# A change to a kernel

A Trainium2 kernel in raw Bass. Each change is traced through the code before it is run; then its result is given, and at the end why.

## The inputs

From the reference program:

~~~python
D_MODEL = 1024
BATCH = 1
SEQ = 1024
DEPTH = 2
HEAD_DIM = 64
POOL_WIDTH = D_MODEL // 4
POOL_WINDOWS = (2, 4, 8, 16)
N_POOL_GROUPS = len(POOL_WINDOWS)
POOL_GC = POOL_WIDTH // N_POOL_GROUPS
ATTN_WIDTH = D_MODEL - POOL_WIDTH
N_ATTN_HEADS = ATTN_WIDTH // HEAD_DIM
DIL_PATTERNS = ((128, 1), (512, 4), (2048, 16))
HEADS_PER_PATTERN = N_ATTN_HEADS // len(DIL_PATTERNS)
ROT_DIM = HEAD_DIM // 4
ROPE_THETA = 500000.0
BLK = 128
D_FF = 4 * D_MODEL
PLE_DIM = 256
EPS = 1e-6
DEPTH_2 = 1
ATT_HEAD_DIM = 64
D_ATT = D_MODEL // 2
N_ATT_HEADS = D_ATT // ATT_HEAD_DIM
D_CONV = D_MODEL // 2
N_CONV_GROUPS = 8
CONV_WIDTH = 31
Q_BLOCK = 128
LN_EPS = 1e-5
GATE_INIT_STD = 0.02
DEEPNORM_ALPHA = (2 * DEPTH_2) ** 0.25
DEEPNORM_BETA = (8 * DEPTH_2) ** -0.25
IN_WIDTHS = (D_ATT, D_ATT, D_ATT, D_ATT, D_CONV, D_CONV, D_CONV, D_MODEL, D_MODEL)
D_IN = sum(IN_WIDTHS)
_first_inputs = second_inputs
_narrow_inputs = second_inputs
_drawn_inputs = setup_inputs
def setup_inputs(seed=0):
    out = dict(first_inputs(seed))
    for name, value in second_inputs(seed + 1).items():
        if name != "x":
            out[name + "_2"] = value
    return out
def setup_inputs(seed=0):
    import zlib
    import numpy as np
    out = dict(_drawn_inputs(seed))
    spreads = {}
    factors = {'norm1': 4.762,
     'pool_scale': 5.034,
     'norm3': 200.0,
     'norm2': 8.0,
     'p': 4.289,
     'w_gate': 6.149,
     'w_ple': 4.282}
    for name, (base, spread) in spreads.items():
        noise = np.random.default_rng([zlib.crc32(name.encode()), seed]).standard_normal(out[name].shape)
        drawn = base * np.exp(spread * noise) if base else spread * noise
        out[name] = __import__('jax').numpy.asarray(drawn.astype(out[name].dtype))
    for name, factor in factors.items():
        out[name] = (out[name] * factor).astype(out[name].dtype)
    return out
~~~

## The kernel

This version passes the check below. Parts that the changes do not touch are left out, as marked.

~~~python
import math
import numpy as np
import concourse.bass as bass
from concourse import mybir
F32 = mybir.dt.float32
F32R = mybir.dt.float32r
I32 = mybir.dt.int32
ALU = mybir.AluOpType
ACT = mybir.ActivationFunctionType
P = 128
KC = 8
S = 1024
HALF = 512
ROUND = 12582912.0
TWO_PI = 2.0 * math.pi
PI_A = 6.28125
PI_B = float(np.float32(np.round((TWO_PI - PI_A) * 2 ** 20) / 2 ** 20))
PI_C = float(np.float32(TWO_PI - PI_A - PI_B))
BIG = 1.0e30
W_IN, W_OUT, FFN, GATE = 0, 20, 28, 92
PANELS = 108
BLOCKS = 4
HN1, CAT, HN2, HID, PLE, HN3 = 0, 8, 16, 24, 56, 58
SOURCES = 66
COMBINE = 14
ROTARY_STEPS, FFN_STEPS = 24, 8
STEPS = ROTARY_STEPS + BLOCKS * FFN_STEPS
TABLE_SIN, TABLE_COS = 9, 11
UNITS = 32
GROUPS = 3
GLU, QKV, Z_ATT, G_ATT, Z_CONV, G_CONV, W_OUT2, PANELS2 = 0, 8, 20, 24, 40, 44, 60, 68
XN, ATT, CONV, MERGED = 0, 8, 12, 16
TAPS = 31
LN_MEAN1 = 3
LN_CENTRED1 = LN_MEAN1 + 2
LN_VAR1 = LN_MEAN1 + 5 + 4
LN_SCALED1 = LN_VAR1 + 2
LN_MEAN2 = LN_VAR1 + 5 + 16
# ... lines 39 to 41 left out
SMALL = 11
CAP = 40.0
TILES = [(hd, half, kb, max(0, kb * P - half * HALF)) for hd in range(8) for half in range(2)
         for kb in range(4 * half + 3, -1, -1)]
DIAGONAL = [kb // 4 == half for _, half, kb, _ in TILES]
FIRST = [kb == 4 * half + 3 for _, half, kb, _ in TILES]
LAST = [kb == 0 for _, _, kb, _ in TILES]
GROUP = [2 * hd + half for hd, half, _, _ in TILES]
def in_pattern(x, g):
    if g == 1:
        return x.rearrange("p (n i r) -> p r n i", n=2, i=128, r=4)
    if g == 2:
        return x.rearrange("p (i r) -> p r i", i=64, r=16)
    return x
def like_pattern(x, g):
    if g == 1:
        return x.rearrange("p (r n i) -> p r n i", r=4, n=2, i=128)
    if g == 2:
        return x.rearrange("p (r i) -> p r i", r=16, i=64)
    return x
def has_prev(g, j):
    return (g == 0 and j > 0) or (g == 1 and j % 2 == 1)
def two_blocks(nc, x, p, positions, norm1, w_in, pool_w, pool_scale, w_out, norm2, w_up, w_down,
# ... lines 65 to 67 left out
    DEPTH = norm1.shape[0]
    X = KC
    N1, S1 = X + DEPTH * PANELS, DEPTH * SOURCES
    L1 = DEPTH * 3
    D = x.shape[2]
    SCALE = 64 ** -0.5
    ALPHA = 2 ** 0.25
    cursor = [-(-nc.sbuf_base // 64) * 64]
    def place(name, shape, dt=F32, at=None):
        size = 4 * int(np.prod(shape[1:]))
        offset = cursor[0] if at is None else at
        if at is None:
            cursor[0] += -(-size // 32) * 32
        return nc.alloc_sbuf_tensor_at(name, shape, dt, offset=offset)
    TILE = 4 * S
# ... lines 83 to 85 left out
    P_hi = place("P_hi", [P, KC, S], F32R)
    P_lo = place("P_lo", [P, KC, S], F32R)
    at_Q = cursor[0]
    Q_hi = place("Q_hi", [P, KC, S], F32R)
    Q_lo = place("Q_lo", [P, KC, S], F32R)
# ... lines 91 to 94 left out
    rstd = place("rstd", [P, S])
    at_tmp = cursor[0]
    tmp = place("tmp", [P, S])
# ... lines 98 to 100 left out
    ident = place("ident", [P, P])
# ... lines 102 to 107 left out
    gains = place("gains", [P, 3, KC])
# ... lines 109 to 121 left out
    qk = place("qk", [P, 4, S], at=at_Q)
    v_tok = place("v_tok", [P, 2, 8, P], at=at_Q + 4 * TILE)
    attn = place("attn", [P, 6, S], at=at_Q + 6 * TILE)
    pool_u = place("pool_u", [P, 2, S], at=at_Q + 12 * TILE)
    v_feat = place("v_feat", [P, 2, S], at=at_Q + 14 * TILE)
    mix = place("mix", [P, 2, S], at=at_Q + 14 * TILE)
    rows = place("rows", [P, 6, S], at=at_Q)
    sumsq_Q = place("sumsq_Q", [P, S], at=at_Q + 15 * TILE)
    p_raw = place("p_raw", [P, 8, 256], at=at_Q + 13 * TILE)
    x_raw = place("x_raw", [P, 8, D], at=at_P)
    sumsq_P = place("sumsq_P", [P, S], at=at_P + 15 * TILE)
    pos_int = place("pos_int", [P, S], I32, at=at_Q)
    pos = place("pos", [P, S], at=at_Q + TILE)
    ang = place("ang", [P, S], at=at_Q + 2 * TILE)
    turns = place("turns", [P, S], at=at_Q + 3 * TILE)
    q2 = place("q2", [P, 4, S], at=at_Q)
    k2 = place("k2", [P, 4, S], at=at_Q + 4 * TILE)
    v2 = place("v2", [P, 4, 8, P], at=at_Q + 8 * TILE)
    att2 = place("att2", [P, 4, S], at=at_Q + 12 * TILE)
    branch_hi = place("branch_hi", [P, 4, S], F32R, at=at_Q)
    branch_lo = place("branch_lo", [P, 4, S], F32R, at=at_Q + 4 * TILE)
    merged = place("merged", [P, KC, S], at=at_Q + 8 * TILE)
    merged_lo = place("merged_lo", [P, KC, S], F32R, at=at_Q)
    merged_hi = place("merged_hi", [P, KC, S], F32R, at=at_h)
    conv_in = place("conv_in", [P, 4, S], at=at_h)
    conv_out = place("conv_out", [P, 4, S], at=at_h + 4 * TILE)
    resid = place("resid", [P, KC, S], at=at_Q + 8 * TILE)
    y_out = place("y_out", [P, 8, D], at=at_P)
    soft = place("soft", [P, 4, HALF], at=at_rope)
    stick = place("stick", [P, 2, HALF], at=at_tmp)
    later = place("later", [P, 2, HALF], at=at_rstd)
# ... lines 153 to 157 left out
    ring = [nc.alloc_psum_tensor(f"ring{i}", [P, S], F32) for i in range(2)]
    aux = [nc.alloc_psum_tensor(f"aux{i}", [P, S], F32) for i in range(2)]
    sem = nc.alloc_semaphore
# ... lines 161 to 164 left out
    p_loaded = sem("p_loaded")
    raw_loaded = [sem("raw_loaded0"), sem("raw_loaded1")]
    out_stored = sem("out_stored")
    consts_made = sem("consts_made")
    w_hi_ready = sem("w_hi_ready")
    w_ready = sem("w_ready")
    mix_step = sem("mix_step")
    panel_done = sem("panel_done")
    stat_done = sem("stat_done")
    swapped = sem("swapped")
    v_turned = sem("v_turned")
    scored = sem("scored")
    probs_turned = sem("probs_turned")
    attended = sem("attended")
    rows_turned = sem("rows_turned")
    pooled = sem("pooled")
    weights_spread = sem("weights_spread")
    p_turned = sem("p_turned")
    slot_free = sem("slot_free")
    table_step = sem("table_step")
    dve_step = sem("dve_step")
    summed = sem("summed")
    rstd_ready = sem("rstd_ready")
    rotated = sem("rotated")
    source_ready = sem("source_ready")
    cleared = sem("cleared")
    masked = sem("masked")
    max_ready = sem("max_ready")
    probs_taken = sem("probs_taken")
    dve_weighed = sem("dve_weighed")
    mix_done = sem("mix_done")
    combined = sem("combined")
    gated = sem("gated")
    sin_done = sem("sin_done")
    hi_ready = sem("hi_ready")
# ... lines 200 to 236 left out
    w_up_d = w_up.rearrange("l (k p) f -> l p k f", p=P)
    w_down_d = w_down.rearrange("l (b k p) f -> l b p k f", p=P, k=KC)
    w_gate_d = w_gate.rearrange("l (k p) f -> l p k f", p=P)
    w_ple_d = w_ple.rearrange("l (k p) f -> l p k f", p=P)
    p_d = p.rearrange("l o (t q) c -> l (o q) t c", q=P)
# ... lines 242 to 248 left out
    def _(sp):
        for t in range(8):
            sp.dma_start(x_raw[:, t], x_d[:, t]).then_inc(x_loaded, 16)
        sp.dma_start(pos_int[:], positions.partition_broadcast(P).rearrange("p o s -> p (o s)")).then_inc(const_loaded, 16)
        sp.dma_start(rate[:], rates).then_inc(const_loaded, 16)
        sp.dma_start(final_gain[:], final_norm.rearrange("(k q) -> q k", q=P)).then_inc(const_loaded, 16)
        small_loads = [(bias2[:], b_in_2[0].rearrange("(k q) -> q k", q=P)),
                       (conv_par[:, 0], conv_b_2[0].rearrange("(k q) -> q k", q=P)),
# ... lines 257 to 262 left out
        assert len(small_loads) == SMALL
        def panel(n, slot, src, kc=KC):
            sp.wait_ge(w_ready, n - X + 1)
            sp.dma_start(w_raw[:, slot, 0:kc], src).then_inc(raw_loaded[slot], 16)
        with sp.Fori(0, DEPTH) as l:
            N0 = X + l * PANELS
            sp.wait_ge(summed, l * 24 + 8)
            for i, norm in enumerate((norm1, norm2, norm3)):
                sp.dma_start(gains[:, i], norm[l].rearrange("(k q) -> q k", q=P)).then_inc(gains_loaded, 16)
            sp.dma_start(pool_gain[:], pool_scale[l].rearrange("(k q) -> q k", q=P)).then_inc(gains_loaded, 16)
            sp.wait_ge(consts_made, 1)
            for c in range(2):
                for e in range(2):
                    sp.dma_start(pool_bd[64 * e:64 * e + 64, c, 64 * e:64 * e + 64], pool_w_d[l][c, e]).then_inc(gains_loaded, 16)
            def exchange(f):
                g, i = (f - 2) // 6, (f - 2) % 6
                if f < 2 or i >= 4:
                    return
                if i == 0:
                    sp.wait_ge(slot_free, N0 + f + 1)
                else:
                    sp.wait_ge(rotated, l * 12 + 4 * g + i)
                for lo in (0, 64):
                    sp.dma_start(tmp[lo:lo + 8], qk[lo + 8:lo + 16, i]).then_inc(swapped, 16)
                    sp.dma_start(tmp[lo + 8:lo + 16], qk[lo:lo + 8, i]).then_inc(swapped, 16)
            for f in range(20):
                c = f if f < 2 else 2 + ((f - 2) % 6 // 2) * 6 + (f - 2) // 6 * 2 + f % 2
                panel(N0 + max(f - 1, 0), f % 2, w_in_d[l][:, :, c * P:(c + 1) * P])
                exchange(f - 3)
            for f in range(8):
                panel(N0 + W_OUT + f - 1, f % 2, w_out_d[l][:, :, f * P:(f + 1) * P])
                if f < 3:
                    exchange(W_OUT - 3 + f)
            with sp.Fori(0, BLOCKS) as b:
                for f in range(8):
                    panel(N0 + b * 16 + (FFN + f - 1), f % 2, w_up_d[l][:, :, bass.ds(b * D + f * P, P)])
                for f in range(8):
                    panel(N0 + b * 16 + (FFN + 7 + f), f % 2, w_down_d[l][b][:, :, f * P:(f + 1) * P])
            sp.wait_ge(panel_done, N0 + FFN + 16 * (BLOCKS - 1) + 8)
            sp.dma_start(p_raw[:], p_d[l]).then_inc(p_loaded, 16)
            for f in range(8):
                panel(N0 + GATE + 2 * f - 1, 0, w_gate_d[l][:, :, f * P:(f + 1) * P])
                panel(N0 + GATE + 2 * f, 1, w_ple_d[l][:, :, f * P:(f + 1) * P], 2)
        for dst, src in small_loads:
            sp.dma_start(dst, src).then_inc(small_loaded, 16)
        w_in2_d = w_in_2[0].rearrange("(k q) f -> q k f", q=P)
        w_ap_d = w_att_proj_2[0].rearrange("(k q) f -> q k f", q=P)
        w_cp_d = w_conv_proj_2[0].rearrange("(k q) f -> q k f", q=P)
        w_out2_d = w_out_2[0].rearrange("(k q) f -> q k f", q=P)
        def panel2(m, src, f, kc=KC):
            panel(N1 + m - 1, m % 2, src[:, :, f * P:(f + 1) * P], kc)
        for f in range(4):
            panel2(GLU + 2 * f, w_in2_d, 16 + f)
            panel2(GLU + 2 * f + 1, w_in2_d, 20 + f)
        for f in range(12):
# ... lines 318 to 331 left out
        for f in range(KC):
            sp.wait_ge(y_taken, f + 1)
            sp.dma_start(out_d[:, :, f * P:f * P + P], y_out[:, :, f * P:f * P + P]).then_inc(out_stored, 16)
        sp.wait_ge(out_stored, 16 * KC)
    @block.gpsimd
    def _(pool):
        done, base = 0, 0
        def settled():
            nonlocal done
            done += 1
            pool.wait_ge(mix_step, base + done)
# ... lines 343 to 347 left out
        g.memset(small[:, 0:1], 1e-6).then_inc(consts_made, 1)
        g.memset(ident[:], 0.0).then_inc(mix_step, 1)
        settled()
        g.affine_select(out=ident[:], in_=ident[:], compare_op=ALU.not_equal, fill=1.0, base=0, pattern=[[-1, P]], channel_multiplier=1).then_inc(mix_step, 1)
        settled()
        g.memset(ones[:], 1.0).then_inc(w_ready, 1)
# ... lines 354 to 379 left out
        before = done
        one = ones[:, 0:1].rearrange("p (a b) -> p a b", a=1)
        def split(n, used, nth, slot, kc=KC):
            pool.wait_ge(raw_loaded[slot], nth)
            pool.wait_ge(panel_done, used)
            g.tensor_tensor(w_hi[:, slot, 0:kc], w_raw[:, slot, 0:kc], one.broadcast_to([P, kc, P]), ALU.mult).then_inc(w_hi_ready, 1)
            pool.wait_ge(w_hi_ready, n - X + 1)
            g.tensor_tensor(w_lo[:, slot, 0:kc], w_raw[:, slot, 0:kc], w_hi[:, slot, 0:kc].bitcast(F32), ALU.subtract).then_inc(w_ready, 1)
        MIX = 19
        with pool.Fori(0, DEPTH) as l:
            N0, R0 = X + l * PANELS, l * (PANELS * 8)
            def layer_split(f, b=0, kc=KC):
                split(N0 + b * 16 + f, N0 + b * 16 + max(f - 1, 0), R0 + b * 128 + 16 * (f // 2 + 1), f % 2, kc)
# ... lines 393 to 397 left out
            def window(dst, src, w, part=slice(0, P)):
                g.tensor_tensor(dst[part, 0:w], src[part, 0:w], ones[part, 0:w], ALU.mult).then_inc(mix_step, 1)
                settled()
                g.tensor_tensor(dst[part, w:S], src[part, w:S], src[part, 0:S - w], ALU.add).then_inc(mix_step, 1)
                settled()
# ... lines 403 to 430 left out
        def split2(m, kc=KC):
            split(N1 + m, N1 + m - 1, (N1 - X) * 8 + 16 * (m // 2 + 1), m % 2, kc)
# ... lines 433 to 451 left out
    def _(pe):
        t = nc.tensor
        pe.wait_ge(consts_made, 2)
        def product(slot, src_hi, src_lo, kc, ready):
            for k in range(kc):
                pe.wait_ge(source_ready, ready + k + 1)
                for half in range(2):
                    cols = slice(half * HALF, half * HALF + HALF)
                    o = ring[slot][:, cols]
                    t.matmul(o, w_hi[:, slot, k], src_hi[:, k, cols], start=(k == 0), stop=False)
                    t.matmul(o, w_hi[:, slot, k], src_lo[:, k, cols], start=False, stop=False)
                    mm = t.matmul(o, w_lo[:, slot, k], src_hi[:, k, cols], start=False, stop=(k == kc - 1))
            return mm
        def panel(n, used, slot, src_hi, src_lo, ready, kc=KC):
            pe.wait_ge(w_ready, n - X + 2)
            pe.wait_ge(slot_free, used)
            product(slot, src_hi, src_lo, kc, ready).then_inc(panel_done, 1)
        def sum_squares(sumsq, n_summed):
            pe.wait_ge(summed, n_summed)
            for half in range(2):
                mm = t.matmul(aux[0][:, half * HALF:half * HALF + HALF], ones[:], sumsq[:, half * HALF:half * HALF + HALF], start=True, stop=True)
            mm.then_inc(stat_done, 1)
# ... lines 474 to 481 left out
        with pe.Fori(0, DEPTH) as l:
            N0, S0 = X + l * PANELS, l * SOURCES
            A0 = l * (GROUPS * UNITS)
            def layer_panel(f, src_hi, src_lo, source, b=0, kc=KC):
                panel(N0 + b * 16 + f, N0 + b * 16 + max(f - 1, 0), f % 2, src_hi, src_lo, S0 + (b * 8 if source == HID else 0) + source, kc)
            def turn_v(g, i):
                pe.wait_ge(slot_free, N0 + 2 + 6 * g + 4 + i + 1)
                if g or i:
                    pe.wait_ge(v_taken, l * 6 + 2 * g + i)
                if g:
                    pe.wait_ge(attn_taken, l * (GROUPS * UNITS // 2) + g * UNITS // 2)
                for j in range(8):
                    mm = t.transpose(aux[0][:, j * P:j * P + P], v_feat[:, i, j * P:j * P + P], ident[:])
                mm.then_inc(v_turned, 1)
            def attention(g):
                A = A0 + g * UNITS
# ... lines 498 to 500 left out
                for s in range(UNITS + 3):
# ... lines 502 to 511 left out
                    if 0 <= u < UNITS:
# ... lines 513 to 516 left out
                        for b in range(2 if has_prev(g, j) else 1):
                            mm = t.transpose(ring[1][:, HALF * (u % 2) + b * P:HALF * (u % 2) + b * P + P],
                                             tmp[:, 256 * (u % 2) + b * P:256 * (u % 2) + b * P + P], ident[:])
                        mm.then_inc(probs_turned, 1)
                    u = s - 3
                    if 0 <= u < UNITS:
# ... lines 523 to 530 left out
                        for b, jj in enumerate(blocks):
                            mm = t.matmul(o, v_tok[:, c, jj, rows_], tmp[:, HALF + 256 * (u % 2) + b * P:HALF + 256 * (u % 2) + b * P + P],
                                          start=(b == 0), stop=(b == len(blocks) - 1))
                        mm.then_inc(attended, 1)
            sum_squares(sumsq_P, l * 24 + 8)
            for f in range(2):
# ... lines 537 to 548 left out
            for c in range(2):
                for half in range(2):
                    cols = slice(half * HALF, half * HALF + HALF)
                    mm = t.matmul(ring[c][:, cols], pool_bd[:, c], pool_u[:, c, cols], start=True, stop=True)
                mm.then_inc(pooled, 1)
            for i, where in enumerate((aux[0], aux[1], ring[0], ring[1], aux[0], aux[1])):
                if i == 0:
                    pe.wait_ge(attn_taken, (l + 1) * (GROUPS * UNITS // 2))
                    pe.wait_ge(exped, A0 + GROUPS * UNITS)
                if i in (2, 3):
                    pe.wait_ge(source_ready, S0 + CAT + i - 1)
                if i >= 4:
                    pe.wait_ge(rows_taken, l * 6 + i - 3)
                for j in range(8):
                    mm = t.transpose(where[0:4, j * P:j * P + P], (row_max if i < 3 else row_sum)[:, i % 3, j], ident[:])
                mm.then_inc(rows_turned, 1)
            for i in range(6):
                g = i // 2
                if i == 0:
                    pe.wait_ge(combined, l * COMBINE + COMBINE)
                    pe.wait_ge(rows_taken, (l + 1) * 6)
                if i >= 2:
                    pe.wait_ge(dve_weighed, l * 6 + i - 1)
                for half in range(2):
                    cols = slice(half * HALF, half * HALF + HALF)
                    mm = t.matmul(aux[i % 2][:, cols], head_rows[0:4, i % 2], rows[0:4, g, cols], start=True, stop=True)
                mm.then_inc(weights_spread, 1)
            for f in range(8):
                layer_panel(W_OUT + f, P_hi, P_lo, CAT)
            sum_squares(sumsq_Q, l * 24 + 16)
            with pe.Fori(0, BLOCKS) as b:
                for f in range(8):
                    layer_panel(FFN + f, Q_hi, Q_lo, HN2, b)
                for f in range(8):
                    layer_panel(FFN + 8 + f, P_hi, P_lo, HID, b)
            pe.wait_ge(p_loaded, (l + 1) * 16)
            for c in range(2):
                pe.wait_ge(slot_free, N0 + GATE - 1 + c)
                for b in range(8):
                    mm = t.transpose(ring[c][:, b * P:b * P + P], p_raw[:, b, c * P:c * P + P], ident[:])
                mm.then_inc(p_turned, 1)
            sum_squares(sumsq_Q, l * 24 + 24)
            for f in range(8):
                if f < 2:
                    pe.wait_ge(source_ready, S0 + PLE + 2)
                layer_panel(GATE + 2 * f, Q_hi, Q_lo, HN3)
                layer_panel(GATE + 2 * f + 1, P_hi, P_lo, PLE, kc=2)
        def panel2(m, src_hi, src_lo, source, kc=KC):
            panel(N1 + m, N1 + m - 1, m % 2, src_hi, src_lo, S1 + source, kc)
        sum_squares(sumsq_P, 8 + 24 * DEPTH)
        for m in range(QKV):
            panel2(m, P_hi, P_lo, XN)
        def turn_v2(i):
            pe.wait_ge(slot_free, N1 + QKV + 8 + i + 1)
            if i >= 1:
                pe.wait_ge(v2_taken, i)
            for j in range(8):
                mm = t.transpose(aux[0][:, j * P:j * P + P], v2_feat[:, j * P:j * P + P], ident[:])
            mm.then_inc(v2_turned, 1)
        for i in range(12):
            panel2(QKV + i, P_hi, P_lo, XN)
# ... lines 610 to 614 left out
        def z_bank(i, col):
            return ring[i % 4 // 2][:, HALF * (i % 2) + col:HALF * (i % 2) + HALF]
        for s in range(len(TILES) + 3):
# ... lines 618 to 626 left out
            if 0 <= i < len(TILES):
# ... lines 628 to 633 left out
                if not FIRST[i]:
                    pe.wait_ge(z_later, sum(not x for x in LAST[:i]))
                    before = TILES[i - 1][3]
                    mm = t.matmul(z_bank(i, before), neg_ones[:], later[:, i % 2, before:], start=False, stop=True, skip_group_check=True)
                mm.then_inc(z_summed, 1)
            i = s - 3
            if 0 <= i < len(TILES):
# ... lines 641 to 650 left out
        def ln_sum(src, n):
            pe.wait_ge(ln_step, n)
            for half in range(2):
                mm = t.matmul(aux[1][:, half * HALF:half * HALF + HALF], ones[:], src[:, half * HALF:half * HALF + HALF], start=True, stop=True)
            mm.then_inc(ln_summed, 1)
        for f in range(4):
            panel2(Z_ATT + f, P_hi, P_lo, XN)
# ... lines 658 to 681 left out
    def _(act):
# ... lines 683 to 687 left out
        def square(k, read, n_summed):
            act.wait_ge(*read)
            if n_summed is not None:
                act.wait_ge(summed, n_summed)
            a.activation(aux[1][:], h[:, k], ACT.Square).then_inc(squared, 1)
        def root(n_stat, n_rstd):
            act.wait_ge(stat_done, n_stat)
            a.activation(rstd[:], aux[0][:], ACT.Sqrt, scale=1.0 / D, bias=small[:, 0:1]).then_inc(root_done, 1)
        for k in range(KC):
            square(k, (slot_free, k + 1), k or None)
        with act.Fori(0, DEPTH) as l:
            N0, S0 = X + l * PANELS, l * SOURCES
            A0 = l * (GROUPS * UNITS)
            def scaled(dst, gain):
                for k in range(KC):
                    a.activation(dst[:, k], h[:, k], ACT.Copy, scale=gain[:, k:k + 1]).then_inc(hi_ready, 1)
            act.wait_ge(gains_loaded, (l + 1) * (16 * 8))
            act.wait_ge(panel_done, N0)
            root(l * 3 + 1, l * 3)
            scaled(P_hi, gains[:, 0])
            for g in range(GROUPS):
                for i in range(2):
                    act.wait_ge(v_turned, l * 6 + 2 * g + i + 1)
                    if i == 0 and g > 0:
                        act.wait_ge(attended, A0 + g * UNITS)
                    a.activation(v_tok[:, i].rearrange("p j c -> p (j c)"), aux[0][:], ACT.Copy).then_inc(v_taken, 1)
                A = A0 + g * UNITS
                def take_outputs(pair):
# ... lines 716 to 725 left out
                    if g == 2:
                        src = src.rearrange("p (r i) -> p r i", r=2)
                    a.activation(dst, src, ACT.Copy).then_inc(attn_taken, 1)
                for u in range(UNITS):
                    c, j, e = u // 16, u // 2 % 8, u % 2
# ... lines 731 to 738 left out
                take_outputs(15)
            act.wait_ge(panel_done, N0 + 20)
            for c in range(2):
                act.wait_ge(pooled, l * 2 + c + 1)
                a.activation(P_hi[:, c], ring[c][:], ACT.Copy, scale=pool_gain[:, c:c + 1]).then_inc(hi_ready, 1)
            for i, where in enumerate((aux[0], aux[1], ring[0], ring[1], aux[0], aux[1])):
                act.wait_ge(rows_turned, l * 6 + i + 1)
                g = i % 3
                src, dst = where[0:4, :], rows[0:4, i]
                src = like_pattern(src, g)
                a.activation(in_pattern(dst, g), src, ACT.Copy).then_inc(rows_taken, 1)
            for g in range(GROUPS):
                act.wait_ge(combined, l * COMBINE + 2 + g + 1)
                a.activation(rows[0:4, g], rows[0:4, g], ACT.Exp, scale=SCALE).then_inc(shares_exped, 1)
            for i in range(6):
                act.wait_ge(dve_weighed, l * 6 + i + 1)
                a.activation(P_hi[:, 2 + i], attn[:, i], ACT.Copy).then_inc(hi_ready, 1)
            for f in range(8):
                square(f, (slot_free, N0 + W_OUT + f + 1), l * 24 + 8 + f)
            act.wait_ge(rstd_ready, l * 3 + 1)
            act.wait_ge(weights_spread, (l + 1) * 6)
            root(l * 3 + 2, l * 3 + 1)
            scaled(Q_hi, gains[:, 1])
            def hidden(b, f):
                act.wait_ge(dve_step, l * STEPS + ROTARY_STEPS + b * FFN_STEPS + f + 1)
                act.wait_ge(panel_done, N0 + b * 16 + (FFN + f + 1))
                a.activation(P_hi[:, f], tmp[:], ACT.Copy).then_inc(hi_ready, 1)
            with act.Fori(0, BLOCKS) as b:
                for f in range(8):
                    hidden(b, f)
            for f in range(8):
                square(f, (slot_free, N0 + GATE - 8 + f + 1), l * 24 + 16 + f)
            for c in range(2):
                act.wait_ge(p_turned, l * 2 + c + 1)
                a.activation(P_hi[:, c], ring[c][:], ACT.Copy).then_inc(hi_ready, 1)
            root(l * 3 + 3, l * 3 + 2)
            scaled(Q_hi, gains[:, 2])
            for f in range(8):
                act.wait_ge(slot_free, N0 + GATE + 2 * f + 1)
                a.activation(tmp[:], tmp[:], ACT.Sigmoid).then_inc(sigmoided, 1)
                square(f, (gated, l * 8 + f + 1), l * 24 + 24 + f)
        act.wait_ge(gated, 8 * DEPTH)
        act.wait_ge(panel_done, N1)
        root(L1 + 1, L1)
        for k in range(KC):
            act.wait_ge(normed, k + 1)
            a.activation(P_hi[:, k], h[:, k], ACT.Copy).then_inc(hi_ready, 1)
        def gate(m, col, func):
            act.wait_ge(slot_free, N1 + m)
            act.wait_ge(panel_done, N1 + m + 1)
            a.activation(tmp[:], ring[m % 2][:], func, bias=bias2[:, col:col + 1]).then_inc(slot_free, 1)
        act.wait_ge(small_loaded, 16 * SMALL)
        for f in range(4):
            m = GLU + 2 * f + 1
            act.wait_ge(panel_done, N1 + m + 1)
            act.wait_ge(slot_free, N1 + m - 1)
            a.activation(tmp[:], ring[1][:], ACT.Sigmoid, bias=bias2[:, 20 + f:21 + f]).then_inc(glued, 1)
        for i in range(4):
            act.wait_ge(v2_turned, i + 1)
            a.activation(v2[:, i].rearrange("p j c -> p (j c)"), aux[0][:], ACT.Copy).then_inc(v2_taken, 1)
        def z_cols(i):
            return slice(HALF * (i % 2) + TILES[i][3], HALF * (i % 2) + HALF)
        a.preload_act_table_set("natural_log_exp_and_others")
        for s in range(len(TILES) + 4):
# ... lines 803 to 816 left out
            if 0 <= i < len(TILES) and LAST[i]:
# ... lines 818 to 820 left out
                a.activation(att2[e, hd // 2, half * HALF:half * HALF + HALF], aux[0][e, HALF * (G % 2):HALF * (G % 2) + HALF], ACT.Copy)\
                    .then_inc(z_taken, 1)
        def branch_high(f, source):
            act.wait_ge(branched, (f + 1) if source == ATT else 4 + f + 1)
            a.activation(branch_hi[:, f], (att2 if source == ATT else conv_out)[:, f], ACT.Copy).then_inc(hi_ready, 1)
        for f in range(4):
            gate(Z_ATT + f, 12 + f, ACT.Silu)
            branch_high(f, ATT)
        def ln_square(k, src, n):
            act.wait_ge(ln_step, n)
            a.activation(aux[1][:], src, ACT.Square).then_inc(ln_squared, 1)
        def ln_deviation(n, width):
            act.wait_ge(ln_summed, n)
            a.activation(rstd[:], aux[1][:], ACT.Sqrt, scale=1.0 / width, bias=small[:, 3:4]).then_inc(ln_root, 1)
        for f in range(8):
            gate(G_ATT + 2 * f, 28 + f, ACT.Sigmoid)
# ... lines 837 to 850 left out
        for k in range(KC):
            act.wait_ge(merging, k + 1)
            a.activation(merged_hi[:, k], merged[:, k], ACT.Copy).then_inc(hi_ready, 1)
        for k in range(KC):
            ln_square(k, resid[:, k], LN_CENTRED2 + (7 + k if k else 0))
        ln_deviation(4, D)
        for k in range(KC):
            act.wait_ge(ln_step, LN_SCALED2 + k)
            a.activation(resid[:, k], resid[:, k], ACT.Identity, scale=out_par[:, 1, k:k + 1], bias=out_par[:, 2, k:k + 1]).then_inc(ln_silued, 1)
    @block.vector
    def _(dve):
        v = nc.vector
        at_table = 0
        def table_settled():
            nonlocal at_table
            at_table += 1
            dve.wait_ge(table_step, at_table)
        v.memset(tmp[:], 0.0).then_inc(table_step, 1)
        table_settled()
        dve.wait_ge(const_loaded, 16 * 3)
# ... lines 871 to 889 left out
        def take_y(k):
            dve.wait_ge(y_turned, k + 1)
            v.tensor_copy(y_out[:, :, k * P:k * P + P], ring[k % 2][:].rearrange("p (b c) -> p b c", b=8)).then_inc(y_taken, 1)
        def add_squares(sumsq, f, n_squared, n_summed):
            dve.wait_ge(squared, n_squared)
            if f == 0:
                v.tensor_copy(sumsq[:], aux[1][:]).then_inc(summed, 1)
            else:
                dve.wait_ge(summed, n_summed)
                v.tensor_tensor(sumsq[:], aux[1][:], sumsq[:], ALU.add).then_inc(summed, 1)
        for k in range(KC):
            dve.wait_ge(panel_done, k + 1)
            v.tensor_copy(h[:, k], ring[k % 2][:]).then_inc(slot_free, 1)
            if k >= 1:
                add_squares(sumsq_P, k - 1, k, k - 1)
        add_squares(sumsq_P, 7, 8, 7)
        dve.wait_ge(sin_done, 2)
        dve.wait_ge(slot_free, KC)
        with dve.Fori(0, DEPTH) as l:
            N0, S0 = X + l * PANELS, l * SOURCES
            A0 = l * (GROUPS * UNITS)
            rotary = 0
            def low_parts(hi, lo, gain, source, stat):
                for k in range(KC):
                    dve.wait_ge(hi_ready, S0 + source + k + 1)
                    if k == KC - 1:
                        dve.wait_ge(stat_done, stat)
                    v.scalar_tensor_tensor(lo[:, k], h[:, k], gain[:, k:k + 1], hi[:, k].bitcast(F32), ALU.mult, ALU.subtract)\
                        .then_inc(source_ready, 1)
            def invert_rms(n):
                dve.wait_ge(root_done, n)
                v.reciprocal(rstd[:], rstd[:]).then_inc(rstd_ready, 1)
            def low_part(lo, hi, src, source):
                dve.wait_ge(hi_ready, S0 + source + 1)
                v.tensor_tensor(lo, src, hi.bitcast(F32), ALU.subtract).then_inc(source_ready, 1)
            dve.wait_ge(gains_loaded, (l + 1) * (16 * 8))
            dve.wait_ge(panel_done, N0)
            dve.wait_ge(summed, l * 24 + 8)
            low_parts(P_hi, P_lo, gains[:, 0], HN1, l * 3 + 1)
            invert_rms(l * 3 + 1)
            for f in range(2):
                dve.wait_ge(rstd_ready, l * 3 + 1)
                dve.wait_ge(panel_done, N0 + f + 1)
                v.tensor_tensor(pool_u[:, f], ring[f][:], rstd[:], ALU.mult).then_inc(slot_free, 1)
            for g in range(GROUPS):
                if g == 1:
                    dve.wait_ge(mix_done, l + 1)
                for i in range(6):
                    n = 2 + 6 * g + i
                    dve.wait_ge(panel_done, N0 + n + 1)
                    dst = qk[:, i] if i < 4 else v_feat[:, i - 4]
                    v.tensor_tensor(like_pattern(dst, g), in_pattern(ring[n % 2][:], g), in_pattern(rstd[:], g), ALU.mult)\
                        .then_inc(slot_free, 1)
                    if 1 <= i <= 4:
# ... lines 944 to 950 left out
                        dve.wait_ge(dve_step, l * STEPS + rotary)
                        v.tensor_tensor(qk[:, c], qk[:, c], tmp[:], ALU.add).then_inc(rotated, 1)
                A = A0 + g * UNITS
                dve.wait_ge(rotated, l * 12 + 4 * g + 4)
                def take_probs(u):
                    n = 2 * P if has_prev(g, u // 2 % 8) else P
                    dve.wait_ge(probs_turned, A + u + 1)
                    if u >= 2:
                        dve.wait_ge(attended, A + u - 1)
                    v.tensor_copy(tmp[:, HALF + 256 * (u % 2):HALF + 256 * (u % 2) + n], ring[1][:, HALF * (u % 2):HALF * (u % 2) + n])\
                        .then_inc(probs_taken, 1)
                for u in range(UNITS):
# ... lines 963 to 971 left out
                    v.tensor_tensor_reduce(out=tmp[:, 256 * (u % 2):256 * (u % 2) + n], in0=ring[0][:, HALF * (u % 2):HALF * (u % 2) + n],
                                           in1=m, scale=1.0, scalar=-3.0e38, op0=ALU.add, op1=ALU.max, accum_out=col).then_inc(masked, 1)
                    dve.wait_ge(masked, A + u + 1)
                    v.tensor_scalar(neg_max[:, u % 2:u % 2 + 1], col, -SCALE, None, ALU.mult).then_inc(max_ready, 1)
                take_probs(UNITS - 2)
                take_probs(UNITS - 1)
            dve.wait_ge(panel_done, N0 + 20)
            for c in range(2):
                dve.wait_ge(hi_ready, S0 + CAT + c + 1)
                v.scalar_tensor_tensor(P_lo[:, c], ring[c][:], pool_gain[:, c:c + 1], P_hi[:, c].bitcast(F32), ALU.mult, ALU.subtract)\
                    .then_inc(source_ready, 1)
            C0 = l * COMBINE
            r = [rows[0:4, i] for i in range(6)]
# ... lines 985 to 990 left out
            for g in range(GROUPS):
                v.tensor_tensor(r[g], r[g], top, ALU.subtract).then_inc(combined, 1)
            for g in range(GROUPS):
                dve.wait_ge(shares_exped, l * 3 + g + 1)
# ... lines 995 to 1003 left out
            for g in range(GROUPS):
                v.tensor_tensor(r[g], r[g], r[3], ALU.mult).then_inc(combined, 1)
            for i in range(6):
                dve.wait_ge(weights_spread, l * 6 + i + 1)
                v.tensor_tensor(attn[:, i], aux[i % 2][:], attn[:, i], ALU.mult).then_inc(dve_weighed, 1)
                if i >= 1:
                    low_part(P_lo[:, 1 + i], P_hi[:, 1 + i], attn[:, i - 1], CAT + 1 + i)
            low_part(P_lo[:, 7], P_hi[:, 7], attn[:, 5], CAT + 7)
            def residual(n, f):
                dve.wait_ge(panel_done, n + 1)
                v.tensor_tensor(h[:, f], ring[f % 2][:], h[:, f], ALU.add).then_inc(slot_free, 1)
            for f in range(8):
                residual(N0 + W_OUT + f, f)
                if f >= 1:
                    add_squares(sumsq_Q, f - 1, l * 24 + 8 + f, l * 24 + 8 + f - 1)
            add_squares(sumsq_Q, 7, l * 24 + 16, l * 24 + 15)
            dve.wait_ge(slot_free, N0 + FFN)
            low_parts(Q_hi, Q_lo, gains[:, 1], HN2, l * 3 + 2)
            invert_rms(l * 3 + 2)
            assert rotary == ROTARY_STEPS
            def up(b, f):
                dve.wait_ge(rstd_ready, l * 3 + 2)
                dve.wait_ge(panel_done, N0 + b * 16 + (FFN + f + 1))
                v.scalar_tensor_tensor(tmp[:], ring[f % 2][:], 0.0, rstd[:], ALU.max, ALU.mult).then_inc(slot_free, 1)
                dve.wait_ge(slot_free, N0 + b * 16 + (FFN + f + 1))
                at = l * STEPS + ROTARY_STEPS + b * FFN_STEPS
                v.tensor_tensor(tmp[:], tmp[:], tmp[:], ALU.mult).then_inc(dve_step, 1)
                dve.wait_ge(dve_step, at + f + 1)
                dve.wait_ge(hi_ready, S0 + b * 8 + (HID + f + 1))
                v.tensor_tensor(P_lo[:, f], tmp[:], P_hi[:, f].bitcast(F32), ALU.subtract).then_inc(source_ready, 1)
                dve.wait_ge(source_ready, S0 + b * 8 + (HID + f + 1))
            with dve.Fori(0, BLOCKS - 1) as b:
                for f in range(8):
                    up(b, f)
                for f in range(8):
                    residual(N0 + b * 16 + (FFN + 8 + f), f)
                dve.wait_ge(slot_free, N0 + b * 16 + (FFN + 16))
            for f in range(8):
                up(BLOCKS - 1, f)
            for f in range(8):
                residual(N0 + (GATE - 8 + f), f)
                if f >= 1:
                    add_squares(sumsq_Q, f - 1, l * 24 + 16 + f, l * 24 + 16 + f - 1)
            add_squares(sumsq_Q, 7, l * 24 + 24, l * 24 + 23)
            dve.wait_ge(slot_free, N0 + GATE)
            for c in range(2):
                low_part(P_lo[:, c], P_hi[:, c], ring[c][:], PLE + c)
            dve.wait_ge(p_turned, (l + 1) * 2)
            low_parts(Q_hi, Q_lo, gains[:, 2], HN3, l * 3 + 3)
            invert_rms(l * 3 + 3)
            for f in range(8):
                dve.wait_ge(rstd_ready, l * 3 + 3)
                dve.wait_ge(panel_done, N0 + GATE + 2 * f + 1)
                if f >= 1:
                    dve.wait_ge(gated, l * 8 + f)
                v.tensor_tensor(tmp[:], ring[0][:], rstd[:], ALU.mult).then_inc(slot_free, 1)
                dve.wait_ge(sigmoided, l * 8 + f + 1)
                dve.wait_ge(panel_done, N0 + GATE + 2 * f + 2)
                v.tensor_tensor(tmp[:], ring[1][:], tmp[:], ALU.mult).then_inc(slot_free, 1)
                dve.wait_ge(slot_free, N0 + GATE + 2 * f + 2)
                v.tensor_tensor(h[:, f], h[:, f], tmp[:], ALU.add).then_inc(gated, 1)
                if f >= 1:
                    add_squares(sumsq_P, f - 1, l * 24 + 24 + f, l * 24 + 24 + f - 1)
            add_squares(sumsq_P, 7, l * 24 + 32, l * 24 + 31)
# ... lines 1068 to 1070 left out
        dve.wait_ge(rstd_ready, L1 + 1)
        def low_part2(lo, hi, src, source):
            dve.wait_ge(hi_ready, S1 + source + 1)
            v.tensor_tensor(lo, src, hi.bitcast(F32), ALU.subtract).then_inc(source_ready, 1)
        for k in range(KC):
            v.scalar_tensor_tensor(h[:, k], h[:, k], final_gain[:, k:k + 1], rstd[:], ALU.mult, ALU.mult).then_inc(normed, 1)
            if k >= 1:
                dve.wait_ge(normed, k)
                low_part2(P_lo[:, k - 1], P_hi[:, k - 1], h[:, k - 1], XN + k - 1)
        dve.wait_ge(normed, KC)
        dve.wait_ge(stat_done, L1 + 1)
        low_part2(P_lo[:, 7], P_hi[:, 7], h[:, 7], XN + 7)
        dve.wait_ge(small_loaded, 16 * SMALL)
        dve.wait_ge(source_ready, S1 + 8)
        for f in range(4):
            dve.wait_ge(panel_done, N1 + GLU + 2 * f + 1)
            v.tensor_scalar(conv_in[:, f], ring[0][:], bias2[:, 16 + f:17 + f], None, ALU.add).then_inc(slot_free, 1)
            dve.wait_ge(slot_free, N1 + GLU + 2 * f + 1)
            dve.wait_ge(glued, f + 1)
            v.tensor_tensor(conv_in[:, f], conv_in[:, f], tmp[:], ALU.mult).then_inc(slot_free, 1)
        dve.wait_ge(slot_free, N1 + QKV)
        todo = [(w, c) for w in range(TAPS - 1, -1, -1) for c in range(4)]
        taken = 0
        def convolve(n):
            nonlocal taken
            for w, c in todo[taken:taken + n]:
                tap, shift = taps[:, c, w:w + 1], TAPS - 1 - w
                if shift == 0:
                    v.tensor_scalar(conv_out[:, c], conv_in[:, c], tap, conv_par[:, 0, c:c + 1], ALU.mult, ALU.add)\
                        .then_inc(convolved, 1)
                else:
                    dve.wait_ge(convolved, taken - 3)
                    v.scalar_tensor_tensor(conv_out[:, c, shift:], conv_in[:, c, 0:S - shift], tap, conv_out[:, c, shift:], ALU.mult, ALU.add)\
                        .then_inc(convolved, 1)
                taken += 1
        for i in range(12):
            dve.wait_ge(panel_done, N1 + QKV + i + 1)
            if i < 8:
                dst = (q2 if i < 4 else k2)[:, i % 4]
                v.tensor_scalar(dst, ring[i % 2][:], bias2[:, i:i + 1], SCALE if i < 4 else 1.0, ALU.add, ALU.mult).then_inc(slot_free, 1)
            else:
                if i > 8:
# ... lines 1113 to 1116 left out
        def later_before(i):
            return sum(not x for x in LAST[:i])
# ... lines 1119 to 1150 left out
        def branch(m, f, src, source):
            dve.wait_ge(slot_free, N1 + m + 1)
            v.tensor_tensor(src[:, f], src[:, f], tmp[:], ALU.mult).then_inc(branched, 1)
            dve.wait_ge(branched, (f + 1) if source == ATT else 4 + f + 1)
            low_part2(branch_lo[:, f], branch_hi[:, f], src[:, f], source + f)
# ... lines 1156 to 1160 left out
        def ln_settled(wait=True):
            nonlocal at_ln
            at_ln += 1
            if wait:
                dve.wait_ge(ln_step, at_ln)
        def centre(src, chunks, width, n):
            dve.wait_ge(ln_summed, n)
            v.tensor_scalar(spare[:], aux[1][:], 1.0 / width, None, ALU.mult).then_inc(ln_step, 1)
            ln_settled()
            for k in range(chunks):
                v.tensor_tensor(src[:, k], src[:, k], spare[:], ALU.subtract).then_inc(ln_step, 1)
                ln_settled(k == chunks - 1)
        def add_ln_squares(chunks, first, squares):
            for k in range(chunks):
                dve.wait_ge(ln_squared, squares + k + 1)
                if k == 0:
                    v.tensor_copy(stat_sum[:], aux[1][:]).then_inc(ln_step, 1)
                    ln_settled()
                else:
                    v.tensor_tensor(stat_sum[:], aux[1][:], stat_sum[:], ALU.add).then_inc(ln_step, 1)
                    ln_settled()
# ... lines 1182 to 1202 left out
        def invert_deviation(n):
            dve.wait_ge(ln_root, n)
            v.reciprocal(rstd[:], rstd[:]).then_inc(ln_step, 1)
            ln_settled()
# ... lines 1207 to 1249 left out
_INS = ["x", "p", "positions", "norm1", "w_in", "pool_w", "pool_scale", "w_out", "norm2", "w_up", "w_down", "norm3",
        "w_gate", "w_ple", "final_norm", "w_in_2", "b_in_2", "conv_w_2", "conv_b_2", "conv_ln_g_2", "conv_ln_b_2",
        "w_att_proj_2", "w_conv_proj_2", "b_conv_proj_2", "w_out_2", "ln_g_2", "ln_b_2"]
def rotary_rates():
    rot, half = 16, 8
    inv = np.float32(500000.0) ** (-np.arange(0, rot, 2, dtype=np.float32) / np.float32(rot))
    r = np.zeros((2, 64), np.float32)
    r[:, 0:half], r[:, half:rot] = -inv, inv
    return r.reshape(P, 1)
def kernel(**inputs):
# ... lines 1260 to 1263 left out
    for name in _INS:
        a = np.ascontiguousarray(inputs[name])
        arrays[f"in_{name}"] = a
        args.append(nc.dram_tensor(f"in_{name}", a.shape, mybir.dt.from_np(a.dtype), kind="ExternalInput").ap())
    arrays["rates"] = rotary_rates()
    args.append(nc.dram_tensor("rates", (P, 1), F32, kind="ExternalInput").ap())
    out = nc.dram_tensor("out", (1, S, P * KC), F32, kind="ExternalOutput").ap()
# ... lines 1271 to 1274 left out
~~~

## The check

Each version is built for the chip and then run in the instruction-level simulator with its race detector on. The run must end, and the outputs must be finite and agree with the reference within bounds. A version can fail by a data race, a semaphore race, a deadlock, NaN or inf, wrong values, a read of memory that it has not written, or a refusal by the build. The simulator fills memory that was never written with NaN and refuses most reads of bytes that still belong to an earlier tile.

## Change 1, to the kernel above

~~~diff
--- before.py
+++ after.py
@@ -20,7 +20,7 @@
 W_IN, W_OUT, FFN, GATE = 0, 20, 28, 92
 PANELS = 108
 BLOCKS = 4
-HN1, CAT, HN2, HID, PLE, HN3 = 0, 8, 16, 24, 56, 58
+HN1, CAT, HN2, HID, HN3, PLE = 0, 8, 16, 24, 56, 64
 SOURCES = 66
 COMBINE = 14
 ROTARY_STEPS, FFN_STEPS = 24, 8
@@ -134,6 +134,7 @@
     pos = place("pos", [P, S], at=at_Q + TILE)
     ang = place("ang", [P, S], at=at_Q + 2 * TILE)
     turns = place("turns", [P, S], at=at_Q + 3 * TILE)
+    p_feat = (tmp, rstd)
     q2 = place("q2", [P, 4, S], at=at_Q)
     k2 = place("k2", [P, 4, S], at=at_Q + 4 * TILE)
     v2 = place("v2", [P, 4, 8, P], at=at_Q + 8 * TILE)
@@ -180,6 +181,7 @@
     pooled = sem("pooled")
     weights_spread = sem("weights_spread")
     p_turned = sem("p_turned")
+    p_taken = sem("p_taken")
     slot_free = sem("slot_free")
     table_step = sem("table_step")
     dve_step = sem("dve_step")
@@ -293,13 +295,19 @@
                 panel(N0 + W_OUT + f - 1, f % 2, w_out_d[l][:, :, f * P:(f + 1) * P])
                 if f < 3:
                     exchange(W_OUT - 3 + f)
-            with sp.Fori(0, BLOCKS) as b:
+            with sp.Fori(0, BLOCKS - 1) as b:
                 for f in range(8):
                     panel(N0 + b * 16 + (FFN + f - 1), f % 2, w_up_d[l][:, :, bass.ds(b * D + f * P, P)])
                 for f in range(8):
                     panel(N0 + b * 16 + (FFN + 7 + f), f % 2, w_down_d[l][b][:, :, f * P:(f + 1) * P])
-            sp.wait_ge(panel_done, N0 + FFN + 16 * (BLOCKS - 1) + 8)
-            sp.dma_start(p_raw[:], p_d[l]).then_inc(p_loaded, 16)
+            for f in range(8):
+                at = (BLOCKS - 1) * D + f * P
+                panel(N0 + GATE - 17 + f, f % 2, w_up_d[l][:, :, at:at + P])
+            for f in range(8):
+                panel(N0 + GATE - 9 + f, f % 2, w_down_d[l][BLOCKS - 1][:, :, f * P:(f + 1) * P])
+                if f == 2:
+                    sp.wait_ge(panel_done, N0 + GATE - 8)
+                    sp.dma_start(p_raw[:], p_d[l]).then_inc(p_loaded, 16)
             for f in range(8):
                 panel(N0 + GATE + 2 * f - 1, 0, w_gate_d[l][:, :, f * P:(f + 1) * P])
                 panel(N0 + GATE + 2 * f, 1, w_ple_d[l][:, :, f * P:(f + 1) * P], 2)
@@ -576,21 +584,28 @@
             for f in range(8):
                 layer_panel(W_OUT + f, P_hi, P_lo, CAT)
             sum_squares(sumsq_Q, l * 24 + 16)
-            with pe.Fori(0, BLOCKS) as b:
+            def turn_p(c):
+                if c == 0:
+                    pe.wait_ge(p_loaded, (l + 1) * 16)
+                else:
+                    pe.wait_ge(p_taken, l * 2 + 1)
+                for b in range(8):
+                    mm = t.transpose(aux[0][:, b * P:b * P + P], p_raw[:, b, c * P:c * P + P], ident[:])
+                mm.then_inc(p_turned, 1)
+            with pe.Fori(0, BLOCKS - 1) as b:
                 for f in range(8):
                     layer_panel(FFN + f, Q_hi, Q_lo, HN2, b)
                 for f in range(8):
                     layer_panel(FFN + 8 + f, P_hi, P_lo, HID, b)
-            pe.wait_ge(p_loaded, (l + 1) * 16)
-            for c in range(2):
-                pe.wait_ge(slot_free, N0 + GATE - 1 + c)
-                for b in range(8):
-                    mm = t.transpose(ring[c][:, b * P:b * P + P], p_raw[:, b, c * P:c * P + P], ident[:])
-                mm.then_inc(p_turned, 1)
+            for f in range(8):
+                layer_panel(GATE - 16 + f, Q_hi, Q_lo, HN2)
+            for f in range(8):
+                layer_panel(GATE - 8 + f, P_hi, P_lo, HN3 - 8)
+                if 1 <= f <= 2:
+                    turn_p(f - 1)
+            pe.wait_ge(p_taken, l * 2 + 2)
             sum_squares(sumsq_Q, l * 24 + 24)
             for f in range(8):
-                if f < 2:
-                    pe.wait_ge(source_ready, S0 + PLE + 2)
                 layer_panel(GATE + 2 * f, Q_hi, Q_lo, HN3)
                 layer_panel(GATE + 2 * f + 1, P_hi, P_lo, PLE, kc=2)
         def panel2(m, src_hi, src_lo, source, kc=KC):
@@ -753,12 +768,14 @@
             for i in range(6):
                 act.wait_ge(dve_weighed, l * 6 + i + 1)
                 a.activation(P_hi[:, 2 + i], attn[:, i], ACT.Copy).then_inc(hi_ready, 1)
+            def upper(dst, gain, f):
+                a.activation(dst[:, f], h[:, f], ACT.Copy, scale=gain[:, f:f + 1]).then_inc(hi_ready, 1)
             for f in range(8):
                 square(f, (slot_free, N0 + W_OUT + f + 1), l * 24 + 8 + f)
+                upper(Q_hi, gains[:, 1], f)
             act.wait_ge(rstd_ready, l * 3 + 1)
             act.wait_ge(weights_spread, (l + 1) * 6)
             root(l * 3 + 2, l * 3 + 1)
-            scaled(Q_hi, gains[:, 1])
             def hidden(b, f):
                 act.wait_ge(dve_step, l * STEPS + ROTARY_STEPS + b * FFN_STEPS + f + 1)
                 act.wait_ge(panel_done, N0 + b * 16 + (FFN + f + 1))
@@ -768,11 +785,17 @@
                     hidden(b, f)
             for f in range(8):
                 square(f, (slot_free, N0 + GATE - 8 + f + 1), l * 24 + 16 + f)
+                upper(Q_hi, gains[:, 2], f)
+                if 1 <= f <= 2:
+                    act.wait_ge(source_ready, S0 + HN3)
+                    act.wait_ge(p_turned, l * 2 + f)
+                    a.activation(p_feat[f - 1][:], aux[0][:], ACT.Copy).then_inc(p_taken, 1)
+            act.wait_ge(panel_done, N0 + GATE)
+            act.wait_ge(p_taken, (l + 1) * 2)
             for c in range(2):
-                act.wait_ge(p_turned, l * 2 + c + 1)
-                a.activation(P_hi[:, c], ring[c][:], ACT.Copy).then_inc(hi_ready, 1)
+                a.activation(P_hi[:, c], p_feat[c][:], ACT.Copy).then_inc(hi_ready, 1)
+            act.wait_ge(source_ready, S0 + PLE + 2)
             root(l * 3 + 3, l * 3 + 2)
-            scaled(Q_hi, gains[:, 2])
             for f in range(8):
                 act.wait_ge(slot_free, N0 + GATE + 2 * f + 1)
                 a.activation(tmp[:], tmp[:], ACT.Sigmoid).then_inc(sigmoided, 1)
@@ -909,13 +932,10 @@
             N0, S0 = X + l * PANELS, l * SOURCES
             A0 = l * (GROUPS * UNITS)
             rotary = 0
-            def low_parts(hi, lo, gain, source, stat):
-                for k in range(KC):
-                    dve.wait_ge(hi_ready, S0 + source + k + 1)
-                    if k == KC - 1:
-                        dve.wait_ge(stat_done, stat)
-                    v.scalar_tensor_tensor(lo[:, k], h[:, k], gain[:, k:k + 1], hi[:, k].bitcast(F32), ALU.mult, ALU.subtract)\
-                        .then_inc(source_ready, 1)
+            def lower(hi, lo, gain, source, k):
+                dve.wait_ge(hi_ready, S0 + source + k + 1)
+                v.scalar_tensor_tensor(lo[:, k], h[:, k], gain[:, k:k + 1], hi[:, k].bitcast(F32), ALU.mult, ALU.subtract)\
+                    .then_inc(source_ready, 1)
             def invert_rms(n):
                 dve.wait_ge(root_done, n)
                 v.reciprocal(rstd[:], rstd[:]).then_inc(rstd_ready, 1)
@@ -925,7 +945,10 @@
             dve.wait_ge(gains_loaded, (l + 1) * (16 * 8))
             dve.wait_ge(panel_done, N0)
             dve.wait_ge(summed, l * 24 + 8)
-            low_parts(P_hi, P_lo, gains[:, 0], HN1, l * 3 + 1)
+            for k in range(KC):
+                if k == KC - 1:
+                    dve.wait_ge(stat_done, l * 3 + 1)
+                lower(P_hi, P_lo, gains[:, 0], HN1, k)
             invert_rms(l * 3 + 1)
             for f in range(2):
                 dve.wait_ge(rstd_ready, l * 3 + 1)
@@ -1016,9 +1039,10 @@
                 residual(N0 + W_OUT + f, f)
                 if f >= 1:
                     add_squares(sumsq_Q, f - 1, l * 24 + 8 + f, l * 24 + 8 + f - 1)
+                    lower(Q_hi, Q_lo, gains[:, 1], HN2, f - 1)
             add_squares(sumsq_Q, 7, l * 24 + 16, l * 24 + 15)
-            dve.wait_ge(slot_free, N0 + FFN)
-            low_parts(Q_hi, Q_lo, gains[:, 1], HN2, l * 3 + 2)
+            dve.wait_ge(stat_done, l * 3 + 2)
+            lower(Q_hi, Q_lo, gains[:, 1], HN2, 7)
             invert_rms(l * 3 + 2)
             assert rotary == ROTARY_STEPS
             def up(b, f):
@@ -1042,14 +1066,16 @@
                 up(BLOCKS - 1, f)
             for f in range(8):
                 residual(N0 + (GATE - 8 + f), f)
+                if f == 5:
+                    dve.wait_ge(p_turned, (l + 1) * 2)
                 if f >= 1:
                     add_squares(sumsq_Q, f - 1, l * 24 + 16 + f, l * 24 + 16 + f - 1)
+                    lower(Q_hi, Q_lo, gains[:, 2], HN3, f - 1)
             add_squares(sumsq_Q, 7, l * 24 + 24, l * 24 + 23)
-            dve.wait_ge(slot_free, N0 + GATE)
+            dve.wait_ge(stat_done, l * 3 + 3)
+            lower(Q_hi, Q_lo, gains[:, 2], HN3, 7)
             for c in range(2):
-                low_part(P_lo[:, c], P_hi[:, c], ring[c][:], PLE + c)
-            dve.wait_ge(p_turned, (l + 1) * 2)
-            low_parts(Q_hi, Q_lo, gains[:, 2], HN3, l * 3 + 3)
+                low_part(P_lo[:, c], P_hi[:, c], p_feat[c][:], PLE + c)
             invert_rms(l * 3 + 3)
             for f in range(8):
                 dve.wait_ge(rstd_ready, l * 3 + 3)
~~~

### Trace

1. The diff, hunk by hunk.
 - Constants: `HN3, PLE` become 56 and 64; they offset `hi_ready` and `source_ready`.
 - `p_feat = (tmp, rstd)` is a new name for existing SBUF. `p_taken` is a new semaphore.
 - SP: the last FFN block is unrolled, and the `p_raw` load moves inside its down projection, at f = 2.
 - PE: the last block is unrolled. `turn_p` transposes into `aux[0]` instead of `ring[c]`, and the PLE wait goes.
 - ACT: `upper` is interleaved with the squares. `aux[0]` is copied to `p_feat`, then to `P_hi[:, 0:2]`.
 - DVE: `lower` is interleaved with the residuals. The waits on `slot_free` N0+FFN and N0+GATE go, and waits on `stat_done` and `p_turned` move.

2. SP unroll indices. The old block b=3 gave N0+48+28+f-1 = N0+75+f, and `GATE - 17 + f` is 75+f. For the down half the old value is N0+48+35+f = N0+83+f, and GATE-9 is 83. Columns start at 3*1024+f*128. Weight loads and parities agree.

3. PE unroll. `GATE - 16` = 76 = 28+48, and GATE-8 = 84. The old source offset for down was b*8+HID = 48, and `HN3 - 8` = 48. It does not equal HID, so nothing extra is added. Agrees.

4. Source counts. HID ends at 24+32 = 56. ACT then issues eight `upper` increments (57..64) and two copies to `P_hi` (65, 66). DVE issues `lower` 0..7, then `low_part` with PLE+0 and PLE+1, waiting for `hi_ready` 65 and 66. SOURCES is 66. On PE, HN3 panels wait for 57..64 and PLE panels for 65, 66. For HN2, CAT ends at 16 and `upper` gives 17..24. Consistent.

5. Does the early `upper(Q_hi, gains[:, 1], f)` hit live bytes? Q_hi covers tiles 0..7 of at_Q: `rows` in 0..5 and `attn` 0,1 in 6,7. ACT has waited `slot_free` N0+W_OUT+f+1, which DVE raises after `panel_done` N0+21+f. PE finished its rows matmuls and waited for all CAT sources before that panel, so DVE's attn reads had completed too. ACT's own attn copies raised `hi_ready`, on which those sources depend. Closed by the chain `source_ready`, `panel_done`, `slot_free`.

6. Does `lower` hit live bytes in Q_lo (tiles 8..15)? Tiles 8..11 are attn 2..5 and 12..13 `pool_u`; 14 is `v_feat`/`mix`. All their printed PE reads precede W_OUT panel 0, and the GpSimd mixing is behind `mix_done`. Tile 15 is `sumsq_Q`, which Q_lo[:, 7] overwrites: `dve.wait_ge(stat_done, l * 3 + 2)` stands before that `lower`. Closed.

7. The removed `slot_free` waits protected DVE's read of h after its own write, which the DRAIN does not make safe, as the Trainium skill's VectorE page says. Now `lower` k waits for `hi_ready` S0+source+k+1. ACT raises it only after `square(k, ...)` waited on the residual's `slot_free`. For k=7 at GATE the slot count is N0+GATE, the same value the removed line used. Closed transitively.

8. Interleave cycle in W_OUT? At f=1 DVE does residual 1, then adds square 0 (needs `squared` +9), then `lower` 0 needs upper 0. ACT does square 0, upper 0, then square 1 needs `summed` +9, already given. At f=4 square 3 needs `summed` +11, produced at DVE's f=3 before `lower` 2. At the end, square 7 needs +15 from f=7, and the final add needs `squared` +16; PE then gives stat 2. No cycle.

9. Last-down `upper(Q_hi, gains[:, 2], f)` and `lower`: PE reads Q in up panels through index GATE-9. ACT waits for the residual of GATE-8+f, thus after all of them. The first sumsq_Q write is at f=1, also after. Closed.

10. `p_raw` is 8*256*4 = 8192 bytes at tile 13, so Q_lo[:, 5] and [:, 6]. SP waits `panel_done` N0+GATE-8, meaning panel GATE-9, the last Q_lo reader, completed. DVE overwrites index 5 at f=6; at f=5 it waits `p_turned` (l+1)*2, and its `lower` there is only index 4. Both sides closed.

11. Can SP's placement starve PE? The load at f=2 is for panel GATE-6 and precedes the p load. PE's `turn_p(0)` follows panel GATE-7, and `turn_p(1)` follows GATE-6; both weights are already requested. SP's wait needs only panel GATE-9, loaded earlier. No cycle.

12. The p handshake, layer 0. PE runs panels GATE-8 and GATE-7, waits `p_loaded` 16, and transposes (`p_turned` 1). ACT after upper 1 waits `source_ready` 56 and `p_turned` 1, copies to tmp, `p_taken` 1. PE runs GATE-6, waits `p_taken` 1, `p_turned` 2. ACT at f=2 needs residual 2, i.e. GATE-6, which PE issued before its wait. It copies to rstd, `p_taken` 2. DVE at f=5 finds `p_turned` 2. In layer 1 the thresholds are 32, 3, 3, 4, 4. Live, with one producer for each semaphore.

13. Is `aux[0]` free? Its earlier reader is root 2. `up` waits `rstd_ready` l*3+2, which follows `root_done`, and PE has waited HID sources raised after that. The second transpose waits `p_taken` +1; `sum_squares` follows `p_taken` +2. ACT squares and DVE reads meanwhile use `aux[1]`, separate banks. No bank conflict.

14. Are tmp and rstd free at ACT's copies? Their last readers are `up` 7 of the last block; its P_lo subtraction raises source 56, and the rstd read finished before it under the `slot_free` wait in `up`. ACT waits `source_ready, S0 + HN3`. ACT's own hidden read of tmp is covered through `hi_ready`. Closed.

15. Lifetime of `p_feat`. ACT waits `panel_done` N0+GATE before writing P_hi[:, 0:2], so down matmuls are finished. It waits `p_taken` (l+1)*2 for its own writes. DVE subtracts after `hi_ready`. ACT waits source PLE+2 before root overwrites rstd. DVE's first gate write of tmp waits `rstd_ready`, later still. Closed.

16. Tail cycle? ACT's PLE+2 wait needs DVE `lower` 7, which needs stat 3. PE gives it after `p_taken` 2 and `summed` +24, both before ACT's wait. No cycle.

17. Removed PE wait: rings no longer hold p. Panel GATE waits `slot_free` N0+GATE-1 and GATE+1 waits N0+GATE, so both rings are evacuated. The next layer's gains load waits for that layer's last `summed`, after `lower` 7. Both are in order.

18. Operands: ACT Copy PSUM to F32 SBUF, ACT Copy SBUF to F32R, and DVE subtraction with two SBUF inputs from partition 0 are legal. Tmp's inactive rotary rows keep finite data. The parts of `attention` and `take_outputs` left out are not altered.

19. Nothing found is unordered, cyclic or miscounted. The riskiest new access is ACT parking p in rstd, closed in front by `act.wait_ge(source_ready, S0 + HN3)` and behind by `act.wait_ge(source_ready, S0 + PLE + 2)`. The forecast is that the version passes.

Verdict before the run: it passes the check (chance of passing: 92 in 100).

### Result

The version passed the check.

## Why change 1 passed

A near version deadlocked:

~~~text
DeadlockException: Deadlock detected!
simulate(): machine quiescent with 25 timeline(s) still parked — deadlock:
  core 0 I-13238: parked on SemWait { wait: SyncWait { sync_type: semaphore, id: 122, ant_name: Some("p_turned"), wait_mode: sem_ge_reg, wait_value: None, wait_reg: Some("Activation_tmp_13029") }, receive_overhead_ns: 8 }
  core 0 I-1524: parked on SemWait { wait: SyncWait { sync_type: semaphore, id: 112, ant_name: Some("panel_done"), wait_mode: sem_ge_reg, wait_value: None, wait_reg: Some("Pool_tmp_1521") }, receive_overhead_ns: 35 }
[cut]
~~~

From that version to this one:

~~~diff
--- before.py
+++ after.py
@@ -296,11 +296,17 @@
                 if f < 3:
                     exchange(W_OUT - 3 + f)
-            with sp.Fori(0, BLOCKS) as b:
+            with sp.Fori(0, BLOCKS - 1) as b:
                 for f in range(8):
                     panel(N0 + b * 16 + (FFN + f - 1), f % 2, w_up_d[l][:, :, bass.ds(b * D + f * P, P)])
                 for f in range(8):
                     panel(N0 + b * 16 + (FFN + 7 + f), f % 2, w_down_d[l][b][:, :, f * P:(f + 1) * P])
-            sp.wait_ge(panel_done, N0 + FFN + 16 * (BLOCKS - 1) + 8)
-            sp.dma_start(p_raw[:], p_d[l]).then_inc(p_loaded, 16)
+            for f in range(8):
+                at = (BLOCKS - 1) * D + f * P
+                panel(N0 + GATE - 17 + f, f % 2, w_up_d[l][:, :, at:at + P])
+            for f in range(8):
+                panel(N0 + GATE - 9 + f, f % 2, w_down_d[l][BLOCKS - 1][:, :, f * P:(f + 1) * P])
+                if f == 2:
+                    sp.wait_ge(panel_done, N0 + GATE - 8)
+                    sp.dma_start(p_raw[:], p_d[l]).then_inc(p_loaded, 16)
             for f in range(8):
                 panel(N0 + GATE + 2 * f - 1, 0, w_gate_d[l][:, :, f * P:(f + 1) * P])
@@ -596,6 +602,6 @@
             for f in range(8):
                 layer_panel(GATE - 8 + f, P_hi, P_lo, HN3 - 8)
-                if f < 2:
-                    turn_p(f)
+                if 1 <= f <= 2:
+                    turn_p(f - 1)
             pe.wait_ge(p_taken, l * 2 + 2)
             sum_squares(sumsq_Q, l * 24 + 24)
@@ -781,8 +787,8 @@
                 square(f, (slot_free, N0 + GATE - 8 + f + 1), l * 24 + 16 + f)
                 upper(Q_hi, gains[:, 2], f)
-                if f < 2:
+                if 1 <= f <= 2:
                     act.wait_ge(source_ready, S0 + HN3)
-                    act.wait_ge(p_turned, l * 2 + f + 1)
-                    a.activation(p_feat[f][:], aux[0][:], ACT.Copy).then_inc(p_taken, 1)
+                    act.wait_ge(p_turned, l * 2 + f)
+                    a.activation(p_feat[f - 1][:], aux[0][:], ACT.Copy).then_inc(p_taken, 1)
             act.wait_ge(panel_done, N0 + GATE)
             act.wait_ge(p_taken, (l + 1) * 2)
~~~

The easiest place to break is where SP queues the `p_raw` load. PE blocks in `turn_p(0)` on `p_loaded` between down panels, while SP issues loads in program order. The rule comes from the code: every weight load waits on `w_ready`, and `split` waits on `panel_done`.

Here the load of panel GATE-6 = 86 needs split 84, which needs `panel_done` N0+83. SP then waits `sp.wait_ge(panel_done, N0 + GATE - 8)`, N0+84, and issues `p_raw` under `if f == 2`. PE needs `p_loaded` only after panel 85, so nothing SP waits for lies behind PE's wait.

The near version put `p_raw` after all down loads. The load of panel 91 needs split 89, hence `panel_done` N0+88. PE stopped after panel 84 with the count at N0+85. Split 87 needs N0+86, so Pool waits for ever, SP stalls at the load of panel 89, and `p_raw` is never sent. The message matches: a wait with a `Pool_tmp` register parked on `panel_done`, and one with an `Activation_tmp` register on `p_turned`. The SP and PE waits are likely among the entries cut off. Moving `turn_p` one panel later alone would not break the cycle (not run), since N0+88 is still beyond N0+86.

On a chip. No chip run of this version is shown, and a pass in the simulator leaves that open.

The trace in hindsight. The forecast was right. Step 11 decided it: `p_raw` is queued after the load of panel GATE-6, and its wait needs only panel GATE-9. It left out the `w_ready` wait of the GATE-6 load, which needs `panel_done` N0+83 and is also met.

Step 6 is incomplete: `mix` and `v_feat` occupy tiles 14 and 15, beside `sumsq_Q`. Its `mix_done` part rests on left-out GpSimd lines, and step 11 on left-out `layer_split` calls. The pass settles the liveness doubts of steps 8, 11, 12 and 16 in the simulator, and no race was reported for the reuse in steps 5, 6, 10, 14 and 15.

To carry over. When a wait on a DMA is moved between matmul panels, count which panel completions the issuing queue's earlier loads need through the split chain, and check that none lies behind the new wait.
